# A change to a kernel

A Trainium2 kernel in raw Bass. Each change is traced through the code before it is run; then its result is given, and at the end why.

## The inputs

From the reference program:

~~~python
D_MODEL = 1024
BATCH = 1
SEQ = 2048
DEPTH = 2
DEC_BATCH = 8
DEC_SEQ = 8
PAST_LEN = 2048
PAGE_SIZE = 128
HEAD_DIM = 64
MIX_DIM = D_MODEL
M_HEADS = MIX_DIM // (4 * HEAD_DIM)
R_HEADS = MIX_DIM // (4 * HEAD_DIM)
A_HEADS = MIX_DIM // (2 * HEAD_DIM)
A_KV_HEADS = A_HEADS // 4
M_DIM = M_HEADS * HEAD_DIM
R_DIM = R_HEADS * HEAD_DIM
A_DIM = A_HEADS * HEAD_DIM
A_KV_DIM = A_KV_HEADS * HEAD_DIM
WINDOW = 128
CHUNK = 128
N_BUCKETS = 32
REL_MAX_DIST = 128
ROPE_BASE = 10000.0
NORM_EPS = 1e-6
IN_SPLITS = (M_DIM, M_DIM, M_DIM, M_DIM, M_DIM, M_HEADS, M_HEADS,
             R_DIM, R_DIM, R_DIM, R_DIM,
             A_DIM, A_KV_DIM, A_KV_DIM, A_DIM)
IN_COLS = 5 * M_DIM + 2 * M_HEADS + 4 * R_DIM + 2 * A_DIM + 2 * A_KV_DIM
kernel_name = "hybrid_mlstm_retention_swa_step"
_drawn_inputs = setup_inputs
def setup_inputs(seed: int = 0) -> dict:
    key = jax.random.key(seed)
    ks = jax.random.split(key, 18)
    nrm = jax.random.normal
    f32 = jnp.float32
    gate_base = jnp.stack([jnp.zeros((M_HEADS,), f32), jnp.linspace(3.0, 6.0, M_HEADS, dtype=f32)])
    return {
        "x_prompt": nrm(ks[0], (BATCH, SEQ, D_MODEL), f32),
        "x_sample": nrm(ks[1], (DEC_BATCH, DEC_SEQ, D_MODEL), f32),
        "state_mlstm_C": 0.5 * nrm(ks[2], (DEPTH, DEC_BATCH, M_HEADS, HEAD_DIM, HEAD_DIM), f32),
        "state_mlstm_n": 0.5 * nrm(ks[3], (DEPTH, DEC_BATCH, M_HEADS, HEAD_DIM), f32),
        "state_mlstm_m": 0.5 * nrm(ks[4], (DEPTH, DEC_BATCH, M_HEADS), f32),
        "state_ret_S": 0.5 * nrm(ks[5], (DEPTH, DEC_BATCH, R_HEADS, HEAD_DIM, HEAD_DIM), f32),
        "cache_win_k": nrm(ks[6], (DEPTH, DEC_BATCH, WINDOW, A_KV_HEADS, HEAD_DIM), f32),
        "cache_win_v": nrm(ks[7], (DEPTH, DEC_BATCH, WINDOW, A_KV_HEADS, HEAD_DIM), f32),
        "norm_gain": 1.0 + 0.01 * nrm(ks[8], (DEPTH, D_MODEL), f32),
        "w_in": nrm(ks[9], (DEPTH, D_MODEL, IN_COLS), f32) * D_MODEL ** -0.5,
        "mlstm_gate_bias": gate_base[None] + 0.1 * nrm(ks[10], (DEPTH, 2, M_HEADS), f32),
        "mlstm_norm_gain": 1.0 + 0.01 * nrm(ks[11], (DEPTH, M_DIM), f32),
        "ret_norm_gain": 1.0 + 0.01 * nrm(ks[12], (DEPTH, R_DIM), f32),
        "attn_sinks": 0.5 * nrm(ks[13], (DEPTH, A_HEADS), f32),
        "rel_bias_table": 0.5 * nrm(ks[14], (N_BUCKETS, A_HEADS), f32),
        "w_out": nrm(ks[15], (DEPTH, MIX_DIM, D_MODEL), f32) * MIX_DIM ** -0.5,
        "final_norm_gain": 1.0 + 0.01 * nrm(ks[16], (D_MODEL,), f32),
    }
def setup_inputs(seed=0):
    import zlib
    import numpy as np
    out = dict(_drawn_inputs(seed))
    spreads = {}
    factors = {'norm_gain': 2.835,
     'mlstm_norm_gain': 8.0,
     'ret_norm_gain': 23.487,
     'attn_sinks': 29.943,
     'final_norm_gain': 32.587}
    for name, (base, spread) in spreads.items():
        noise = np.random.default_rng([zlib.crc32(name.encode()), seed]).standard_normal(out[name].shape)
        drawn = base * np.exp(spread * noise) if base else spread * noise
        out[name] = __import__('jax').numpy.asarray(drawn.astype(out[name].dtype))
    for name, factor in factors.items():
        out[name] = (out[name] * factor).astype(out[name].dtype)
    return out
~~~

## The kernel

This version passes the check below. Parts that the changes do not touch are left out, as marked.

~~~python
from contextlib import ExitStack
import numpy as np
import concourse.bass as bass
from concourse import mybir
F32, F16, I32 = mybir.dt.float32, mybir.dt.float16, mybir.dt.int32
ALU = mybir.AluOpType
ACT = mybir.ActivationFunctionType
AX = mybir.AxisListType
D_MODEL, SEQ, DEPTH = 1024, 2048, 2
DEC_BATCH, DEC_SEQ, PAST_LEN = 8, 8, 2048
HD, P = 64, 128
M_HEADS = R_HEADS = 4
# ... lines 13 to 21 left out
MASKED = -1e30
# ... lines 23 to 26 left out
AQ, AK, AV, AZ = 2312, 2824, 2952, 3080
IN_COLS = 3592
BLOCK = {"gates": (MZ, RQ), "mqk": (MQ, MV), "mvo": (MV, MZ), "rqk": (RQ, RV), "rvz": (RV, AQ),
         "akv": (AK, AZ), "aq": (AQ, AK), "az": (AZ, IN_COLS)}
ORDER = ["gates", "mqk", "mvo", "rqk", "rvz", "akv", "aq", "az"]
SAMPLE_ORDER = ["gates", "rqk", "rvz", "akv", "aq", "az", "mqk", "mvo"]
NBLK = len(ORDER)
EARLY = 3
# ... lines 35 to 40 stand in the diff
    at, out = 0, {}
    for name, width in parts:
# ... lines 43 to 53 left out
def shape_constants():
    f = np.float32
    c = np.zeros((P, N128), f)
    def put(name, a):
        lo, hi = C128[name]
        a = np.asarray(a, f).reshape(len(a), -1)
        c[:len(a), lo:hi] = a
# ... lines 61 to 83 left out
    def row(name, a):
        lo, hi = C4[name]
        r[:, lo:hi] = a
# ... lines 87 to 111 left out
def build(nc, A, O):
    ctx = ExitStack()
    with ctx:
        part = [""]
        def sb(name, shape, scope=ctx, dtype=F32):
            return scope.enter_context(nc.sbuf_tensor(name + part[0], shape, dtype))
# ... lines 118 to 125 left out
        class Chain:
            def __init__(self, name, steps):
                self.sem, self.steps, self.k = sem(name), steps, 0
            def begin(self, eng, rnd):
                self.eng, self.base, self.k = eng, rnd * self.steps, 0
            def step(self, ins):
# ... lines 132 to 134 left out
            def end(self):
                assert self.k == self.steps, (self.sem, self.k)
# ... lines 137 to 140 left out
        W = sb("W", [P, KT * IN_COLS])
# ... lines 142 to 159 left out
        def const(name, rows=P):
            lo, hi = C128[name]
            return k128[0:rows, lo:hi]
        def const4(name):
            lo, hi = C4[name]
            return k4[:, lo:hi]
        ident = const("ident")
        T01 = ctx.enter_context(nc.psum_tensor("T01", [P, 1024], F32))
        J01 = ctx.enter_context(nc.psum_tensor("J01", [P, 1024], F32))
        W03 = ctx.enter_context(nc.psum_tensor("W03", [P, 2048], F32))
        T = [T01[:, 0:512], T01[:, 512:1024]]
# ... lines 171 to 181 left out
        def load_w(eng, layer, b):
            lo, hi = BLOCK[b]
# ... lines 184 to 265 left out
        def seen(event, layer):
            o = order_of[event]
            return o.sem, layer * len(o.events) + o.events.index(event) + 1
        S = {name: sem("s_" + name) for name in ["x", "loaded", "vnew", "stored"]}
# ... lines 270 to 272 left out
        C = {n: sem("c_" + n) for n in ["max_ready", "max_stored", "max_loaded", "scale_ready", "t", "hi", "lo_dve",
# ... lines 274 to 285 left out
        def sample_part_in(layer, scope):
# ... lines 287 to 304 left out
            qkM = sb("qkM_s", [P, 4, TS], scope)
# ... lines 306 to 323 left out
            ge = ge_all[0:TS, :]
# ... lines 325 to 352 left out
            with nc.Block() as block:
# ... lines 354 to 409 left out
                def _(pool):
                    for j, b in enumerate(SAMPLE_ORDER):
                        w = BLOCK[b][1] - BLOCK[b][0]
                        for k in range(1, KT, 2):
                            i = KT * (NBLK * layer + j) + k
                            pool.wait_ge(C["hi"], i + 1)
                            nc.gpsimd.tensor_tensor(pair[b][:, k, 1, :], wt[:, i % TRING, 0:w], pair[b][:, k, 0, :],
                                                    ALU.subtract).then_inc(C["lo_pool"], 1)
# ... lines 418 to 430 left out
                def _(pe):
# ... lines 432 to 450 left out
                    nc.tensor.transpose(T[0][0:4, TS:2 * TS], PS[:, MF:MF + 4], idt).then_inc(raised("gate_psum"), 1)
# ... lines 452 to 462 left out
                    last_mm.then_inc(raised("mqk_psum"), 1)
# ... lines 464 to 537 left out
                    last_mm.then_inc(raised("r_out_psum"), 1)
# ... lines 539 to 569 left out
                def _(act):
# ... lines 571 to 582 left out
                    nc.scalar.activation(xy, xl, ACT.Exp, scale=-0.5).then_inc(raised("x_rstd"), 1)
# ... lines 584 to 586 left out
                    def evac(i):
                        b = SAMPLE_ORDER[i]
                        act.wait_ge(s_proj, NBLK * layer + i + 1)
                        lo, hi = BLOCK[b]
                        src = J[i % 2][0:TS, 0:hi - lo]
                        scale = out_scale[0:TS, IDX[b]:IDX[b] + 1]
                        def cp(dst, src):
                            return nc.scalar.activation(dst, src, ACT.Copy, scale=scale)
                        if b == "mvo":
                            cp(vaug[:, :, 0:HD], heads(src[:, 0:256]))
                            cp(PS[:, MO:MZ], src[:, 256:512]).then_inc(s_evac, 1)
# ... lines 598 to 600 left out
                        else:
                            cp(PS[:, lo:hi], src).then_inc(s_evac, 1)
                    def scaled(n):
# ... lines 604 to 611 left out
                        nc.scalar.activation(wt[:, i % TRING, 0:region[b].shape[2]], region[b][:, k, :], ACT.Copy,
                                             scale=gs[:, j, k:k + 1]).then_inc(C["t"], 1)
                    scaled(0)
                    for n in range(NBLK * KT):
# ... lines 616 to 620 left out
                        nc.scalar.copy(pair[b][:, k, 0, :], wt[:, i % TRING, 0:region[b].shape[2]]).then_inc(C["hi"], 1)
# ... lines 622 to 624 left out
                    nc.scalar.activation(ge[:, 768:1280], PS[:, AZ:IN_COLS], ACT.Exp, scale=-1.0).then_inc(raised("gexp_z"), 1)
# ... lines 626 to 628 left out
                    nc.scalar.activation(ge[:, 0:256], PS[:, MO:MZ], ACT.Exp, scale=-1.0).then_inc(raised("gexp_o"), 1)
# ... lines 630 to 634 left out
                    nc.scalar.activation(rln, rex, ACT.Ln, bias=1.0).then_inc(raised("rows_ln"), 1)
                    act.wait_ge(*seen("aqk_psum", layer))
                    act.wait_ge(s_evac, NBLK * L1)
                    act.wait_ge(*seen("mqk_psum", layer))
                    nc.scalar.copy(qkM[:].rearrange("p k t -> p (k t)"), B[3][:, 0:256]).then_inc(raised("mqk"), 1)
# ... lines 640 to 642 left out
                    nc.scalar.activation(rE4, rE4, ACT.Exp).then_inc(raised("rows_exp"), 1)
# ... lines 644 to 654 left out
                    nc.scalar.copy(qkR[:].rearrange("p k t -> p (k t)"), T[1][:, 0:256]).then_inc(raised("rqk"), 1)
                    act.wait_ge(*seen("nback_psum", layer))
                    nc.scalar.copy(nb8[:], T[0][0:DEC_BATCH, 0:256]).then_inc(raised("nback"), 1)
                    act.wait_ge(*seen("h_var", layer))
                    act_s.step(nc.scalar.activation(hl, hvar, ACT.Ln))
                    nc.scalar.activation(hy, hl, ACT.Exp, scale=-0.5).then_inc(raised("h_rstd"), 1)
                    act_s.end()
                @block.vector
                def _(dve):
# ... lines 664 to 708 left out
                    for j in range(NBLK):
                        b = SAMPLE_ORDER[j]
                        for k in range(0, KT, 2):
# ... lines 712 to 714 left out
                            dve.wait_ge(C["hi"], i + 1)
                            V.tensor_tensor(pair[b][:, k, 1, :], wt[:, i % TRING, 0:region[b].shape[2]],
                                            pair[b][:, k, 0, :], ALU.subtract).then_inc(C["lo_dve"], 1)
# ... lines 718 to 735 left out
                    st(V.scalar_tensor_tensor(rlf, rf, 0.0, rln, ALU.min, ALU.subtract))
                    st(V.tensor_tensor_scan(rb, const4("keep"), rlf, 0.0, ALU.mult, ALU.add))
                    st(V.tensor_tensor(rA, ri, rb, ALU.subtract))
# ... lines 739 to 743 left out
                    V.tensor_tensor(by_seq(rE2), mrow[:].unsqueeze(2).to_broadcast([4, DEC_BATCH, DEC_SEQ]), by_seq(rM),
                                    ALU.subtract)
                    V.tensor_tensor(by_seq(rE4), by_seq(rA), ends(rM), ALU.subtract)
# ... lines 747 to 761 left out
                    st(V.tensor_scalar(ge[:, 0:256], ge[:, 0:256], 1.0, None, ALU.add))
                    st(V.reciprocal(ge[:, 0:256], ge[:, 0:256]))
# ... lines 764 to 773 left out
                    for i in range(2):
                        st(V.tensor_tensor(sk[:, 2 * i:2 * i + 2], sk2, mx[:, 2 * i:2 * i + 2], ALU.subtract))
                    V.tensor_scalar(mx, mx, -1.0, None, ALU.mult).then_inc(raised("max"), 1)
                    dve.wait_ge(*seen("tok_psum", layer))
                    st(V.tensor_copy(tok[:, 16:32], T[0][:, 16:32]))
                    st(V.tensor_copy(tok[0:TS, 0:16], T[0][0:TS, 0:16]))
                    V.tensor_tensor(EM, heads(T[1][0:TS, 0:256]), const("mask_s", TS).unsqueeze(1)
# ... lines 781 to 805 left out
                    for i in range(8):
# ... lines 807 to 812 left out
                        if i == 3:
# ... lines 814 to 818 left out
                            st(V.reciprocal(dn, dn))
# ... lines 820 to 833 left out
                    dve.wait_ge(*seen("r_out_psum", layer))
# ... lines 835 to 839 left out
                    st(V.tensor_tensor(HH[:, 0:256], HH[:, 0:256], ge[:, 0:256], ALU.mult))
# ... lines 841 to 848 left out
                    V.tensor_copy(pT[:].rearrange("p t r -> p (t r)"), T[1])
                    V.tensor_copy(pTn.rearrange("p t r -> p (t r)"), T[0][0:DEC_SEQ, :]).then_inc(raised("pT"), 1)
                    dve.wait_ge(*seen("probs", layer))
                    st(V.tensor_tensor(rden, rs, es, ALU.add))
                    st(V.reciprocal(rden, rden))
# ... lines 854 to 858 left out
                    V.tensor_tensor(mix[:, 0:512], HH[:], ge[:, 256:768], ALU.mult)
                    dve.wait_ge(*seen("oT_psum", layer))
                    st(V.tensor_tensor(mix[:, 512:1024], B[0][0:TS, :], ge[:, 768:1280], ALU.mult))
# ... lines 862 to 872 left out
        names = ["x_loaded", "rope_loaded", "mixmr_stored", "mixa_stored", "x_var", "x_rstd", "u_ready",
                 "uT_psum", "uT_hi", "uT_ready",
                 "aqk_psum", "qA_ready", "kA_ready", "kprev_ready", "vprev_ready",
                 "scores_psum", "scores_read", "max_ready", "probs_ready", "pT_psum", "pTa_ready", "pTb_ready",
                 "o_psum", "o_read", "mixa_ready", "proj_done", "proj_evac",
# ... lines 878 to 884 stand in the diff
        c_head = Chain("dve_head", 10)
        c_rows = Chain("dve_rows", 6)
# ... lines 887 to 905 left out
        def prompt_part_in(layer, scope):
            uT = sb("uT", [P, 2, KT, CHUNK], scope, F16)
            PB = sb("PB", [P, IN_COLS], scope)
# ... lines 909 to 914 left out
            qkM = sb("qkM", [P, 4, P], scope)
            qkR = sb("qkR", [P, 4, P], scope)
            EM = sb("EM", [P, 4, P], scope)[:]
            WR = sb("WR", [P, 4, P], scope)[:]
# ... lines 919 to 924 stand in the diff
            mixa = sb("mixa", [P, 512], scope)
# ... lines 926 to 950 left out
                return W03[:, 512:1536].rearrange("p (o r) -> p o r", o=2)[:, :, 0:2 * width]
# ... lines 952 to 957 stand in the diff
            N0 = layer * CHUNKS
# ... lines 959 to 966 left out
            with nc.Block() as block:
                @block.sync
                def _(sp):
                    NE = N0 + CHUNKS
                    def store_states():
                        sp.wait_ge(E["m_out_read"], NE)
                        sp.wait_ge(E["r_out_read"], NE)
# ... lines 974 to 983 left out
                        for name, col in (("win_k_p", AK), ("win_v_p", AV)):
                            sp.dma_start(O[name][layer, 0].rearrange("w k d -> w (k d)"), PB[:, col:col + P]
                                         ).then_inc(prompt_stored, 16)
                    def unit(n, c, attn, project, more):
# ... lines 988 to 992 left out
                        if attn:
# ... lines 994 to 1000 left out
                        if not project:
                            store_states()
                        if attn:
# ... lines 1004 to 1016 left out
                def _(pe):
# ... lines 1018 to 1034 left out
                    def unit(n, c, attn, project, more):
                        if attn:
                            pe.wait_ge(E["proj_evac"], NBLK * n)
                            pe.wait_ge(E["rqk_ready"], n)
                            pe.wait_ge(E["wR_ready"], n)
                            for t in range(4):
                                TR(B[0][:, t * P:(t + 1) * P], PB[:, AQ + t * P:AQ + (t + 1) * P], ident)
                            TR(B[1][:, 0:P], PB[:, AK:AK + P], ident).then_inc(E["aqk_psum"], 1)
                        if project:
                            pe.wait_ge(E["uT_ready"], n + 1)
                            project_block(n, "gates")
                        if attn:
                            pe.wait_ge(E["qA_ready"], n)
                            pe.wait_ge(E["kA_ready"], n)
                            pe.wait_ge(E["r_out_read"], n)
                            if attn == "full":
                                pe.wait_ge(E["kprev_ready"], n - 1)
                            lo = P if attn == "first" else 0
                            for t in range(4):
                                for kv in range(A_KV):
                                    bank = W03[:, 1024:2048] if kv == 0 else W03[:, 0:1024]
                                    mm = MM(bank[:, t * 256 + lo:t * 256 + 256], qTA[64 * kv:64 * kv + 64, t, :],
                                            kTA[64 * kv:64 * kv + 64, lo:256], start=True, stop=True)
                                    if t == 3:
                                        mm.then_inc(E["scores_psum"], 1)
                        if project:
                            project_block(n, "mqk")
                            pe.wait_ge(E["proj_evac"], NBLK * n + 1)
                            TR(T[0][0:4, 0:P], PB[:, MI:MI + 4], ident)
                            TR(T[0][0:4, P:2 * P], PB[:, MF:MF + 4], ident).then_inc(E["rows_psum"], 1)
                            project_block(n, "mvo")
                            pe.wait_ge(E["proj_evac"], NBLK * n + 2)
                            for t in range(4):
                                mm = TR(T[1][:, t * P:(t + 1) * P], PB[:, t * P:(t + 1) * P], ident)
                            mm.then_inc(E["mqk_psum"], 1)
                        if project:
                            project_block(n, "rqk")
                        if attn:
                            pe.wait_ge(E["probs_ready"], n)
                            pe.wait_ge(E["scores_read"], 2 * n)
                            for kv in range(A_KV):
                                for t in range(4):
                                    for s in range(1 if attn == "first" else 0, 2):
# ... lines 1078 to 1080 left out
                        if project:
                            pe.wait_ge(E["rows_ready"], n + 1)
                            pe.wait_ge(E["mqk_ready"], n + 1)
                            MM(T[1], const4("ones"), NB.rearrange("h g t -> h (g t)"), start=True, stop=True)
                            MM(T[0][:, P:P + 2], const4("parity"), dR, start=True, stop=True)
                            TR(T[0][:, 0:P], rowsP[:], ident).then_inc(E["tok_psum"], 1)
                            project_block(n, "rvz")
                        if attn:
                            pe.wait_ge(E["pTa_ready"], n)
                            pe.wait_ge(E["pTb_ready"], n)
                            if attn == "full":
                                pe.wait_ge(E["vprev_ready"], n - 1)
                            for h in range(A_HEADS):
                                kv = slice(HD * (h // 4), HD * (h // 4) + HD)
                                o = B[0][:, h * HD:(h + 1) * HD]
                                if attn == "full":
                                    MM(o, pT[:, h, 0, :], vprev[:, kv], start=True, stop=False)
                                mm = MM(o, pT[:, h, 1, :], PB[:, AV:AV + P][:, kv], start=(attn == "first"), stop=True)
                            mm.then_inc(E["o_psum"], 1)
                        if project:
                            pe.wait_ge(E["mqk_ready"], n + 1)
                            wait(pe, E["m_out_read"], n)
                            for i in range(PAIRS):
                                for h in (2 * i, 2 * i + 1):
                                    MM(odd_bank(h)[:, i * P:(i + 1) * P], qkM[half(h), 2 + i, :], qkM[half(h), i, :],
                                       start=True, stop=True)
                                for h in (2 * i, 2 * i + 1):
                                    mm = MM(odd_bank(h)[:, 256 + 65 * i:321 + 65 * i], qkM[half(h), i, :],
# ... lines 1109 to 1120 left out
                            if attn:
                                pe.wait_ge(E["o_read"], n)
                            for t in range(4):
                                mm = TR(B[0][:, t * P:(t + 1) * P], PB[:, RQ + t * P:RQ + (t + 1) * P], ident)
# ... lines 1125 to 1128 left out
                            wait(pe, E["r_out_read"], n)
# ... lines 1130 to 1140 left out
                            pe.wait_ge(E["wR_ready"], n + 1)
                            pe.wait_ge(E["kt_ready"], n + 1)
                            pe.wait_ge(E["m_out_read"], n + 1)
                            for h in range(R_HEADS):
                                MM(B[3][:, h * HD:(h + 1) * HD], WR[:, slot(h), :], PB[:, RV + h * HD:RV + (h + 1) * HD],
                                   start=True, stop=True)
                            for h in range(R_HEADS):
                                mm = MM(B[3][half(h), 256 + HD * (h // 2):320 + HD * (h // 2)], kt[:, h * HD:(h + 1) * HD],
                                        PB[:, RV + h * HD:RV + (h + 1) * HD], start=True, stop=True)
                            mm.then_inc(E["r_out_psum"], 1)
                    over_chunks(pe, unit)
                @block.scalar
                def _(act):
                    cp, af = nc.scalar.copy, nc.scalar.activation
                    def evac(n, b):
                        i = IDX[b]
                        lo, hi = BLOCK[b]
                        act.wait_ge(E["proj_done"], NBLK * n + i + 1)
                        src = J[i % 2][:, 0:hi - lo]
                        scale = out_scale[:, i:i + 1]
                        def cp(dst, src):
                            return af(dst, src, ACT.Copy, scale=scale)
                        if b == "mvo":
                            cp(vaug[:, :, 0:HD], heads(src[:, 0:256]))
                            cp(PB[:, MO:MZ], src[:, 256:512]).then_inc(E["proj_evac"], 1)
                        elif b == "aq":
                            cp(PB[:, lo:hi].rearrange("p (t k d) -> p k t d", t=4, k=2),
                               src.rearrange("p (k t d) -> p k t d", t=4, k=2)).then_inc(E["proj_evac"], 1)
                        else:
                            cp(PB[:, lo:hi], src).then_inc(E["proj_evac"], 1)
                    def first_norm(n):
                        c_actn.begin(act, n)
                        act.wait_ge(E["x_var"], n + 1)
                        c_actn.step(af(xl, xv, ACT.Ln))
# ... lines 1175 to 1180 stand in the diff
                            for i in range(2):
                                af(half_k(0, i), T[i], ACT.Copy, scale=U_SCALE).then_inc(E["uT_hi"], 1)
                        if attn:
                            act.wait_ge(E["proj_evac"], NBLK * n)
                            wait(act, E["mixa_ready"], n - 1)
                            af(ge[:, 768:1280], PB[:, AZ:IN_COLS], ACT.Exp, scale=-1.0).then_inc(E["gexp_a"], 1)
                            act.wait_ge(E["aqk_psum"], n)
                            cp(qTA[:].rearrange("p k t -> p (k t)"), B[0]).then_inc(E["qA_ready"], 1)
                        if project:
                            wait(act, E["gates_m"], n)
                            evac(n, "gates")
                        if attn:
                            c_acth.begin(act, n - 1)
                            act.wait_ge(E["h_var"], n)
# ... lines 1195 to 1204 stand in the diff
                            for h in range(A_HEADS):
                                op = af(sc[:, h, lo:], sc[:, h, lo:], ACT.Exp, bias=mx[:, h:h + 1], accum_out=rs[:, h:h + 1])
                            op.then_inc(E["probs_ready"], 1)
                        if project:
                            act.wait_ge(E["rows_abs"], n + 1)
                            af(rex, rab, ACT.Exp).then_inc(E["act_rows"], 1)
                            act.wait_ge(E["act_rows"], n + 1)
                            af(rln, rex, ACT.Ln, bias=1.0).then_inc(E["rows_ln"], 1)
# ... lines 1213 to 1215 left out
                            act.wait_ge(E["rows_scan"], n + 1)
                            af(rE2, rM, ACT.Exp, bias=mprev, scale=-1.0)
# ... lines 1218 to 1229 stand in the diff
                            cp(pT[:, 0:4, lo:, :], W03[:, 0:1024].rearrange("p (h s q) -> p h s q", h=4, s=2)[:, :, lo:, :]
                               ).then_inc(E["pTa_ready"], 1)
# ... lines 1232 to 1241 stand in the diff
                            af(ge[:, 512:768], PB[:, RZ:AQ], ACT.Exp, scale=-1.0).then_inc(E["gexp_r"], 1)
                            if attn:
                                act.wait_ge(E["vprev_ready"], n)
# ... lines 1245 to 1251 stand in the diff
                            evac(n, "az")
                    over_chunks(act, unit)
                @block.vector
                def _(dve):
# ... lines 1256 to 1261 left out
                    def norm_rows(n):
                        c_norm.begin(dve, n)
                        st = c_norm.step
# ... lines 1265 to 1276 left out
                    def unit(n, c, attn, project, more):
                        if project:
                            dve.wait_ge(E["uT_psum"], n + 1)
                            for i in range(2):
                                dve.wait_ge(E["uT_hi"], 2 * n + 1 + i)
                                op = V.scalar_tensor_tensor(half_k(1, i), T[i], U_SCALE, half_k(0, i), ALU.mult, ALU.subtract)
                            op.then_inc(E["uT_ready"], 1)
                        if attn:
                            dve.wait_ge(E["aqk_psum"], n)
                            if attn == "full":
# ... lines 1287 to 1289 left out
                            st = c_head.step
                            HR = HH[:, 256:512]
                            dve.wait_ge(E["r_out_psum"], n)
                            st(V.tensor_tensor(by_parity(heads(HR)), parity_banks(256, HD), by_parity(bc(const("inter"), HD)),
                                               ALU.mult))
                            V.tensor_tensor(HR, HR, B[3][:, 0:256], ALU.add)
                            for p in range(PAIRS):
                                op = V.scalar_tensor_tensor(SR[:, p], SR[:, p], const("full")[:, p:p + 1],
                                                            B[3][:, 256 + HD * p:320 + HD * p], ALU.mult, ALU.add)
                            op.then_inc(E["r_out_read"], 1)
                            dve.wait_ge(E["r_out_read"], n)
                            dve.wait_ge(E["h_ready"], n)
                            st(V.tensor_reduce(hsum, heads(HH[:], 8), AX.X, ALU.add))
                            st(V.tensor_scalar(hsum, hsum, -1.0 / HD, None, ALU.mult))
                            st(V.tensor_tensor(heads(HH[:], 8), heads(HH[:], 8), bc(hsum, HD), ALU.add))
# ... lines 1305 to 1311 stand in the diff
                                bank = W03[:, 1024:2048] if kv == 0 else W03[:, 0:1024]
                                V.scalar_tensor_tensor(sc[:, 4 * kv:4 * kv + 4, lo:], heads(bank)[:, :, lo:], QK_SCALE,
                                                       bias[:, 4 * kv:4 * kv + 4, lo:], ALU.mult, ALU.add
# ... lines 1315 to 1317 left out
                            at = c_attn.step
                            at(V.tensor_reduce(mx, sc[:, :, lo:], AX.X, ALU.max))
                            at(V.tensor_tensor(mx, mx, sink[:], ALU.max))
                            at(V.tensor_tensor(sk, sink[:], mx, ALU.subtract))
# ... lines 1322 to 1327 left out
                        if project:
                            c_rows.begin(dve, n)
                            rs_ = c_rows.step
                            dve.wait_ge(E["rows_psum"], n + 1)
                            V.tensor_scalar(ri, T[0][0:4, 0:P], gbias[:, 0:1], None, ALU.add)
                            rs_(V.tensor_scalar(rf, T[0][0:4, P:2 * P], gbias[:, 1:2], None, ALU.add))
                            V.scalar_tensor_tensor(rab, rf, -1.0, rf, ALU.mult, ALU.min).then_inc(E["rows_abs"], 1)
                            dve.wait_ge(E["rows_ln"], n + 1)
                            rs_(V.scalar_tensor_tensor(rlf, rf, 0.0, rln, ALU.min, ALU.subtract))
                            rs_(V.tensor_tensor_scan(rb, const4("ones"), rlf, 0.0, ALU.mult, ALU.add))
                            rs_(V.tensor_tensor(rA, ri, rb, ALU.subtract))
# ... lines 1339 to 1343 left out
                                            ).then_inc(E["rows_scan"], 1)
                            c_rows.end()
# ... lines 1346 to 1353 stand in the diff
                                          W03[:, 1024:2048].rearrange("p (h s q) -> p h s q", h=4, s=2)[:, :, lo:, :]
                                          ).then_inc(E["pTb_ready"], 1)
                        if project:
                            dve.wait_ge(E["tok_psum"], n + 1)
                            V.tensor_copy(tok[:], T[0][:, 0:160].rearrange("p (q c) -> p q c", c=32)[:, :, 0:4])
                            V.tensor_tensor(EM, heads(T[1]), const("mask").unsqueeze(1).to_broadcast([P, 4, P]),
# ... lines 1360 to 1362 left out
                            x8, t1, t2 = heads(PB[:, RQ:RV], 8), heads(rt1, 8), heads(rt2, 8)
                            c_rope.begin(dve, n)
                            V.tensor_tensor(t1, x8, ropet[:, 0:HD].unsqueeze(1).to_broadcast([P, 8, HD]), ALU.mult)
                            for s in range(2):
                                a, b = 32 * s, 32 * (1 - s)
                                c_rope.step(V.tensor_tensor(t2[:, :, a:a + 32], x8[:, :, b:b + 32],
                                                            ropet[:, HD + a:HD + a + 32].unsqueeze(1)
                                                            .to_broadcast([P, 8, 32]), ALU.mult))
                            c_rope.end()
                            V.tensor_tensor(x8, t1, t2, ALU.add).then_inc(E["rope_ready"], 1)
# ... lines 1373 to 1378 stand in the diff
                            at(V.reciprocal(rden, rden))
                            c_attn.end()
# ... lines 1381 to 1384 left out
                        if project:
                            dve.wait_ge(E["mS_psum"], n + 1)
                            dve.wait_ge(E["em_ready"], n + 1)
                            V.scalar_tensor_tensor(slots(EM), slot_banks(P), QK_SCALE, slots(EM),
                                                   ALU.mult, ALU.mult).then_inc(E["wM_ready"], 1)
# ... lines 1390 to 1396 stand in the diff
                            c_mout.begin(dve, n)
                            mo = c_mout.step
# ... lines 1399 to 1407 left out
                            mo(V.reciprocal(dn, dn))
                            mo(V.tensor_tensor(nu[:, :, 0:HD], nu[:, :, 0:HD], bc(dn, HD), ALU.mult))
                            c_mout.end()
                            if attn:
# ... lines 1412 to 1417 stand in the diff
                                dve.wait_ge(w_out_loaded, 16 * (layer + 1))
                                c_wo.begin(dve, layer)
                                c_wo.step(V.tensor_reduce(wo_max8, w_out_sb, AX.X, ALU.max, apply_absolute_value=True))
# ... lines 1421 to 1432 stand in the diff
                    G = nc.gpsimd
                    one = const("one").to_broadcast([P, P])
                    def load_w_out(n):
# ... lines 1436 to 1445 stand in the diff
                            wait(pool, E["mixmr_stored"], 16 * (n - 1))
                            pool.wait_ge(E["gates_m"], n)
# ... lines 1448 to 1455 stand in the diff
                                load_w_out(n)
                        if attn:
# ... lines 1458 to 1467 stand in the diff
                                            ).then_inc(E["gates_r"], 1)
                    over_chunks(pool, unit)
        Q = {n: sem("o_" + n) for n in ["mixT_psum", "mixT_hi", "mixT", "y_psum", "y_added", "y_ready", "var", "rstd", "tok_scale", "mix_scaled"]}
# ... lines 1471 to 1480 left out
        def output_part_in(layer, scope):
# ... lines 1482 to 1512 left out
            def over_tiles(eng, step, counts=lambda t, b, turn: None):
                def one(t):
                    step(t, t % RING, t // RING, TS if t == 0 else P, counts(t, t % RING, t // RING))
                one(0)
                rounds = (TILES - RING - 1) // RING
                with eng.Fori(0, rounds) as i:
                    c = [counts(1 + RING * i + j, (1 + j) % RING, i + (1 + j) // RING) for j in range(RING)]
                    for j in range(RING):
                        step(1 + RING * i + j, (1 + j) % RING, i + (1 + j) // RING, P, c[j])
                for t in range(1 + RING * rounds, TILES):
                    one(t)
            with nc.Block() as block:
# ... lines 1525 to 1534 left out
                def _(sp):
# ... lines 1536 to 1541 left out
                    def step(t, b, turn, rows, c):
# ... lines 1543 to 1555 left out
                    over_tiles(sp, step, counts)
# ... lines 1557 to 1559 left out
                def _(pe):
# ... lines 1561 to 1567 left out
                    def step(t, b, turn, rows, _):
# ... lines 1569 to 1582 left out
                    over_tiles(pe, step)
                loads_mix = nc.scalar
                def ahead(eng, scale, convert, evac, rest):
                    def step(t, b, turn, rows, row):
                        if not isinstance(t, int) or t + 1 < TILES:
                            evac(t + 1, (b + 1) % 2, P, row)
                        if not isinstance(t, int) or t + 2 < TILES:
                            scale(t + 2, (b + 2) % RING, turn + (b + 2) // RING, P)
                        rest(t, b, turn, rows)
                    convert(0, KT // 2)
                    scale(0, 0, 0, TS)
                    convert(KT // 2, KT)
                    scale(1, 1, 0, P)
                    evac(0, 0, TS, CHUNK)
                    over_tiles(eng, step, lambda t, b, turn: keep(eng, (t + 2) * CHUNK) if eng is loads_mix else None)
                @block.scalar
                def _(act):
                    def evac(t, par, rows, row):
                        act.wait_ge(Q["mixT_psum"], K0 + t + 1)
                        wait(act, Q["y_psum"], 2 * (K0 + t - 1))
                        for i in range(2):
                            nc.scalar.copy(mixT[par][:, 0, 4 * i:4 * i + 4, 0:rows], heads4(T[i])[:, :, 0:rows]
# ... lines 1605 to 1607 left out
                    def rest(t, b, turn, rows):
                        if last_layer:
# ... lines 1610 to 1612 left out
                            nc.scalar.activation(y[0:rows], l[0:rows], ACT.Exp, scale=-0.5).then_inc(Q["rstd"], 1)
                            c_outa.end()
                    def scale(t, b, turn, rows):
                        act.wait_ge(Q["tok_scale"], K0 + t + 1)
                        nc.scalar.activation(mixl[b % 2][0:rows, :], mixl[b % 2][0:rows, :], ACT.Copy,
                                             scale=tk[0:rows, 2:3]).then_inc(Q["mix_scaled"], 1)
# ... lines 1619 to 1625 left out
                def _(dve):
# ... lines 1627 to 1664 left out
                    def scale(t, b, turn, rows):
# ... lines 1666 to 1688 left out
                    def convert(first, end):
                        for k in range(first, end):
                            dve.wait_ge(wo_hi_ready, KT * layer + k + 1)
                            V.scalar_tensor_tensor(wo_lo[:, k, :], w_out_sb[:, k, :], wo_s, wo_hi[:, k, :], ALU.mult,
                                                   ALU.subtract).then_inc(wo_lo_ready, 1)
# ... lines 1694 to 1709 left out
def kernel(**inputs):
# ... lines 1711 to 1714 left out
    for name in _INS:
        a = np.ascontiguousarray(inputs[name])
        arrays["in_" + name] = a
        ins[name] = nc.dram_tensor("in_" + name, a.shape, mybir.dt.from_np(a.dtype), kind="ExternalInput").ap()
    for name, a in shape_constants().items():
        arrays["const_" + name] = a
        ins[name] = nc.dram_tensor("const_" + name, a.shape, F32, kind="ExternalInput").ap()
# ... lines 1722 to 1726 left out
~~~

## The check

Each version is built for the chip and then run in the instruction-level simulator with its race detector on. The run must end, and the outputs must be finite and agree with the reference within bounds. A version can fail by a data race, a semaphore race, a deadlock, NaN or inf, wrong values, a read of memory that it has not written, or a refusal by the build. The simulator fills memory that was never written with NaN and refuses most reads of bytes that still belong to an earlier tile. The race detector takes semaphore waits and drains, with what follows from them, as order. Queue order serves between TensorE's matmuls and transposes, except in the row-tile case below; on another engine it does not order a compute instruction's write after an earlier compute instruction's read, whatever the distance. It also counts as data races, when nothing orders them, two engines on one PSUM bank and 32-partition quadrant, reads included; two matmuls from different row tiles of one tiling mode into one bank and quadrant; and two Pool instructions in which different Q7 cores both read or both write the same 16 partitions, the cores being counted from each operand's start partition. A wait on an engine's compute instruction covers its earlier compute instructions. Most reads of SBUF or PSUM bytes last written under another tensor's name are refused, padding included.

## Change 1, to the kernel above

~~~diff
--- before.py
+++ after.py
@@ -35,6 +35,7 @@
 IDX = {b: i for i, b in enumerate(ORDER)}
 U_SCALE = 2.0 ** 10
 EXPONENT = 0x7F800000
+GATE_MAX = 1e30
 TINY = 1e-28
 TOEP = 384
 def layout(parts):
@@ -878,7 +879,7 @@
                  "rows_psum", "rows_abs", "rows_ln", "rows_scan", "rows_exp", "rows_ready", "tok_psum", "em_masked",
                  "em_ready", "mqk_psum", "mqk_ready", "mS_psum", "wM_ready", "m_inter_read", "kw_ready",
                  "m_out_psum", "m_out_read", "rope_ready", "kt_ready", "rqk_psum", "rqk_ready", "rS_psum",
-                 "wR_ready", "r_out_psum", "r_out_read", "gexp_m", "gexp_r", "gexp_a", "ginv_m", "ginv_r", "ginv_a",
+                 "wR_ready", "r_out_psum", "r_out_read", "gexp_m", "gexp_r", "gexp_a", "gate_sums", "gate_firsts", "gate_inverses",
                  "gates_m", "gates_r", "gates_a", "h_ready", "h_var", "h_rstd", "h_normed", "mixmr_ready", "act_rows", "rows_zero"]
         E = {n: sem(n) for n in names}
         c_norm = Chain("dve_norm", 7)
@@ -919,6 +920,7 @@
             kw = sb("kw", [P, 256], scope)
             kt = sb("kt", [P, 256], scope)
             ge = sb("ge", [P, 1280], scope)
+            gr = sb("gr", [P, 1280], scope)
             nu = sb("nu", [P, 4, HD + 1], scope)
             HH = sb("HH", [P, 512], scope)
             mixmr = sb("mixmr", [P, 512], scope)
@@ -952,6 +954,9 @@
             def parity_banks(at, width):
                 return W03[:, 512:1536].rearrange("p (o r) -> p o r", o=2)[:, :, at:at + 2 * width] \
                     .rearrange("p o (i c) -> p o i c", i=2)
+            GATES = {"m": (0, 512), "r": (512, 768), "a": (768, 1280)}
+            def gate_turn(n, which, steps, step):
+                return steps * (3 * n + "mra".index(which)) + step
             def half_k(s, i):
                 return uT[:, s, 4 * i:4 * i + 4, :].rearrange("p k t -> p (k t)")
             x_rows = A["x_prompt"][0] if layer == 0 else x1
@@ -1175,6 +1180,14 @@
                         af(xy, xl, ACT.Exp, scale=-0.5).then_inc(E["x_rstd"], 1)
                         c_actn.end()
                     first_norm(N0)
+                    def gate_log(n, which):
+                        lo, hi = GATES[which]
+                        act.wait_ge(E["gate_sums"], gate_turn(n, which, 1, 1))
+                        af(gr[:, lo:hi], ge[:, lo:hi], ACT.Ln).then_inc(E["gate_firsts"], 1)
+                    def gate_first(n, which):
+                        lo, hi = GATES[which]
+                        act.wait_ge(E["gate_firsts"], gate_turn(n, which, 2, 1))
+                        af(gr[:, lo:hi], gr[:, lo:hi], ACT.Exp, scale=-1.0).then_inc(E["gate_firsts"], 1)
                     def unit(n, c, attn, project, more):
                         if project:
                             act.wait_ge(E["uT_psum"], n + 1)
@@ -1195,10 +1208,12 @@
                             c_acth.step(af(hl, hvar, ACT.Ln))
                             af(hy, hl, ACT.Exp, scale=-0.5).then_inc(E["h_rstd"], 1)
                             c_acth.end()
+                            gate_log(n - 1, "a")
                         if project:
                             wait(act, E["kw_ready"], n)
                             evac(n, "mqk")
                         if attn:
+                            gate_first(n - 1, "a")
                             act.wait_ge(E["max_ready"], n)
                             af(es, sk, ACT.Exp)
                             lo = P if attn == "first" else 0
@@ -1218,12 +1233,12 @@
                             af(rE3, rmt, ACT.Exp, scale=-1.0)
                             cp(cA, rA)
                             af(rE4, rA, ACT.Exp, bias=nML).then_inc(E["rows_exp"], 1)
+                            act.wait_ge(E["mqk_psum"], n + 1)
+                            cp(qkM[:].rearrange("p k t -> p (k t)"), T[1]).then_inc(E["mqk_ready"], 1)
                             act.wait_ge(E["proj_evac"], NBLK * n + 3)
                             if attn:
                                 act.wait_ge(E["mixmr_ready"], n)
                             af(ge[:, 0:512], PB[:, MO:MI], ACT.Exp, scale=-1.0).then_inc(E["gexp_m"], 1)
-                            act.wait_ge(E["mqk_psum"], n + 1)
-                            cp(qkM[:].rearrange("p k t -> p (k t)"), T[1]).then_inc(E["mqk_ready"], 1)
                         if attn:
                             act.wait_ge(E["pT_psum"], 2 * n - 1)
                             lo = 1 if attn == "first" else 0
@@ -1232,10 +1247,12 @@
                         if project:
                             wait(act, E["kt_ready"], n)
                             evac(n, "rqk")
+                            gate_log(n, "m")
                             act.wait_ge(E["em_masked"], n + 1)
                             for h in range(M_HEADS):
                                 op = af(EM[:, slot(h), :], EM[:, slot(h), :], ACT.Exp, bias=tA[:, h:h + 1])
                             op.then_inc(E["em_ready"], 1)
+                            gate_first(n, "m")
                             wait(act, E["gates_r"], n)
                             evac(n, "rvz")
                             act.wait_ge(E["proj_evac"], NBLK * n + 5)
@@ -1245,7 +1262,9 @@
                             evac(n, "akv")
                             act.wait_ge(E["rqk_psum"], n + 1)
                             cp(qkR[:].rearrange("p k t -> p (k t)"), B[0]).then_inc(E["rqk_ready"], 1)
+                            gate_log(n, "r")
                             evac(n, "aq")
+                            gate_first(n, "r")
                             if more:
                                 first_norm(n + 1)
                             wait(act, E["gates_a"], n)
@@ -1305,7 +1324,6 @@
                             st(V.tensor_tensor(sq, HH[:], HH[:], ALU.mult))
                             st(V.tensor_reduce(hvar, heads(sq, 8), AX.X, ALU.add))
                             V.tensor_scalar(hvar, hvar, 1.0 / HD, EPS, ALU.mult, ALU.add).then_inc(E["h_var"], 1)
-                            gate_inverse(n - 1, "a", 768, 1280)
                             lo = P if attn == "first" else 0
                             for kv in range(A_KV):
                                 dve.wait_ge(E["scores_psum"], 2 * n - 1 + kv)
@@ -1346,8 +1364,8 @@
                             dve.wait_ge(E["rows_exp"], n + 1)
                             V.tensor_copy(mprev, rmt[:, P - 1:P])
                             V.tensor_scalar(dR, const4("pair"), rE2[:, P - 1:P], None, ALU.mult).then_inc(E["rows_ready"], 1)
-                            gate_inverse(n, "m", 0, 512)
                         if attn:
+                            gate_inverse(n - 1, "a")
                             dve.wait_ge(E["pT_psum"], 2 * n)
                             lo = 1 if attn == "first" else 0
                             V.tensor_copy(pT[:, 4:8, lo:, :],
@@ -1373,6 +1391,7 @@
                             dve.wait_ge(E["em_masked"], n + 1)
                             V.scalar_tensor_tensor(heads(kw[:]), heads(PB[:, MK:MV]), QK_SCALE, bc(tE4, HD),
                                                    ALU.mult, ALU.mult).then_inc(E["kw_ready"], 1)
+                            gate_inverse(n, "m")
                         if attn:
                             dve.wait_ge(E["probs_ready"], n)
                             at(V.tensor_tensor(rden, rs, es, ALU.add))
@@ -1390,7 +1409,6 @@
                             V.tensor_tensor(by_parity(nu[:]), parity_banks(256, HD + 1),
                                             by_parity(bc(tE2, HD + 1)), ALU.mult
                                             ).then_inc(E["m_inter_read"], 1)
-                            gate_inverse(n, "r", 512, 768)
                             dve.wait_ge(E["rope_ready"], n + 1)
                             V.tensor_tensor(heads(kt[:]), heads(PB[:, RK:RV]), bc(const("tail"), HD), ALU.mult
                                             ).then_inc(E["kt_ready"], 1)
@@ -1412,6 +1430,7 @@
                                 dve.wait_ge(E["mixmr_ready"], n)
                             V.tensor_tensor(heads(HH[:, 0:256]), nu[:, :, 0:HD], heads(ge[:, 0:256]), ALU.mult
                                             ).then_inc(E["h_ready"], 1)
+                            gate_inverse(n, "r")
                             if more:
                                 norm_rows(n + 1)
                             else:
@@ -1421,12 +1440,14 @@
                                 V.tensor_reduce(wo_max, wo_max8, AX.X, ALU.max).then_inc(wo_max_ready, 1)
                             dve.wait_ge(E["rS_psum"], n + 1)
                             V.tensor_tensor(slots(WR), slot_banks(P), slots(heads(const("dmat"))), ALU.mult).then_inc(E["wR_ready"], 1)
-                    def gate_inverse(n, which, lo, hi):
-                        i = "mra".index(which)
-                        dve.wait_ge(E["gexp_" + which], n + 1)
-                        V.tensor_scalar(ge[:, lo:hi], ge[:, lo:hi], 1.0, None, ALU.add).then_inc(E["ginv_" + which], 1)
-                        dve.wait_ge(E["ginv_" + which], 2 * n + 1)
-                        V.reciprocal(ge[:, lo:hi], ge[:, lo:hi]).then_inc(E["ginv_" + which], 1)
+                    def gate_inverse(n, which):
+                        lo, hi = GATES[which]
+                        y, y0 = ge[:, lo:hi], gr[:, lo:hi]
+                        dve.wait_ge(E["gate_firsts"], gate_turn(n, which, 2, 2))
+                        V.tensor_tensor(y, y, y0, ALU.mult).then_inc(E["gate_inverses"], 1)
+                        dve.wait_ge(E["gate_inverses"], gate_turn(n, which, 2, 1))
+                        V.scalar_tensor_tensor(y, y, 2.0, y0, ALU.subtract, ALU.mult, reverse0=True
+                                               ).then_inc(E["gate_inverses"], 1)
                     over_chunks(dve, unit)
                 @block.gpsimd
                 def _(pool):
@@ -1436,10 +1457,14 @@
                         pool.wait_ge(E["proj_done"], NBLK * n + IDX["mvo"] + 1)
                         pool.dma_start(w_out_sb, A["w_out"][layer].rearrange("(k p) n -> p k n", p=P)
                                        ).then_inc(w_out_loaded, 16)
+                    def gate_sum(n, which):
+                        lo, hi = GATES[which]
+                        pool.wait_ge(E["gexp_" + which], n + 1)
+                        G.tensor_scalar(ge[:, lo:hi], ge[:, lo:hi], 1.0, GATE_MAX, ALU.add, ALU.min
+                                        ).then_inc(E["gate_sums"], 1)
                     def unit(n, c, attn, project, more):
                         if attn:
-                            pool.wait_ge(E["ginv_a"], 2 * n)
-                            G.tensor_tensor(ge[:, 768:1280], ge[:, 768:1280], PB[:, AZ:IN_COLS], ALU.mult).then_inc(E["gates_a"], 1)
+                            gate_sum(n - 1, "a")
                             pool.wait_ge(E["scores_psum"], 2 * n)
                             G.tensor_tensor(kTA[:, 0:P], kTA[:, P:2 * P], one, ALU.mult).then_inc(E["kprev_ready"], 1)
                             pool.wait_ge(E["h_normed"], n)
@@ -1448,8 +1473,13 @@
                             pool.wait_ge(E["gates_r"], n)
                             G.tensor_tensor(mixmr[:], HH[:], ge[:, 256:768], ALU.mult).then_inc(E["mixmr_ready"], 1)
                         if project:
+                            gate_sum(n, "m")
+                        if attn:
+                            pool.wait_ge(E["gate_inverses"], gate_turn(n - 1, "a", 2, 2))
+                            G.tensor_tensor(ge[:, 768:1280], ge[:, 768:1280], PB[:, AZ:IN_COLS], ALU.mult).then_inc(E["gates_a"], 1)
+                        if project:
                             c_pool.begin(pool, n)
-                            pool.wait_ge(E["ginv_m"], 2 * n + 2)
+                            pool.wait_ge(E["gate_inverses"], gate_turn(n, "m", 2, 2))
                             c_pool.step(G.tensor_tensor(ge[:, 256:512], ge[:, 256:512], PB[:, MZ:MI], ALU.mult))
                             G.tensor_tensor(ge[:, 256:512], ge[:, 256:512], head_g[:, 0:256], ALU.mult).then_inc(E["gates_m"], 1)
                             if not more:
@@ -1458,10 +1488,10 @@
                             pool.wait_ge(E["o_psum"], n)
                             G.tensor_tensor(vprev[:], PB[:, AV:AV + P], one, ALU.mult).then_inc(E["vprev_ready"], 1)
                             pool.wait_ge(E["o_read"], n)
-                            pool.wait_ge(E["gates_a"], n)
                             G.tensor_tensor(mixa[:], mixa[:], ge[:, 768:1280], ALU.mult).then_inc(E["mixa_ready"], 1)
                         if project:
-                            pool.wait_ge(E["ginv_r"], 2 * n + 2)
+                            gate_sum(n, "r")
+                            pool.wait_ge(E["gate_inverses"], gate_turn(n, "r", 2, 2))
                             c_pool.step(G.tensor_tensor(ge[:, 512:768], ge[:, 512:768], PB[:, RZ:AQ], ALU.mult))
                             c_pool.end()
                             G.tensor_tensor(ge[:, 512:768], ge[:, 512:768], head_g[:, 256:512], ALU.mult
~~~

### Trace

Step 1, hunks in order.
- `GATE_MAX = 1e30` is new.
- Semaphores `ginv_m/r/a` become `gate_sums`, `gate_firsts` and `gate_inverses`.
- `gr` [P, 1280] F32 is new, 5120 bytes per partition.
- `GATES` and `gate_turn` are new.
- ACT: `gate_log` and `gate_first` are defined and called for a(n-1), m(n) and r(n). The `qkM` copy moves before the `gexp_m` activation.
- DVE: `gate_inverse` a moves after the rows block, m after `kw`, r after `h_ready`. Its body becomes two products.
- Pool: `gate_sum` is new. The `gates_a` product moves after `gate_sum(n, "m")`. The waits on `ginv_*` are renamed. `pool.wait_ge(E["gates_a"], n)` before the `mixa` product is removed.

Step 2, counts of `gate_sums`. The wait value is 3n+1, 3n+2, 3n+3 for m, r, a. Unit 0 on Pool does m (1) and r (2). Unit 1 does a(0) (3), m(1) (4), r(1) (5). The closing unit n=NE does only a(NE-1), reaching 3·NE. Layer 1 starts at n=CHUNKS with 3·CHUNKS already counted. Each wait names exactly its own increment, and only Pool increments.

Step 3, `gate_firsts`. Values are 2(3n+i)+1 and +2. ACT issues log a, first a, log m, first m, log r, first r. For n=1: a(0) gives 5, 6; m(1) gives 7, 8; r(1) gives 9, 10. Between a log and its first there is only an evacuation or the EM exponentials, which increment other semaphores. `gate_first` waits for its log before reading `gr`, so that ACT read after write holds.

Step 4, `gate_inverses`. DVE order is a(n-1), m(n), r(n), two increments each, by one engine. The second product waits for the first. The counts match. The helper is defined after `unit` but before `over_chunks(dve, unit)` calls it.

Step 5, could `gr` be overwritten while DVE reads it? ACT writes the a range for n-1 after `gate_sums` 3n. Pool issued that sum after its unit n-1 wait on `gate_inverses` for a(n-2), so the old DVE read is done. For m and r Pool likewise waited for the previous inverse before the next sum. All three ranges are ordered through Pool. `gr` is written by the log before its first read.

Step 6, `ge`. `gexp_m` overwrites [0:512] after `mixmr_ready` n; Pool reached that product through `h_normed` n, which follows the DVE `h_ready` read. `gexp_a` waits for `mixa_ready` n-1. The chain exp → `gexp_*` → Pool sum → `gate_sums` → ACT log → `gate_firsts` → DVE covers each handover. `h_ready` reads ge[0:256] after the `mo` steps; their body is unprinted, but the Chain takes `eng` and wraps each instruction.

Step 7, moved `qkM` copy. It waits for `mqk_psum` n+1, which PE raises after its n-1 reads of `qkM`. PE needs the mqk transposes' inputs only at `proj_evac` 8n+2, already done on ACT. No new cycle appears; `mqk_ready` merely comes earlier.

Step 8, is there a cycle through the r gate? ACT's log r needs Pool's sum r, which needs `o_psum`, `o_read` and the inverse of m. DVE's inverse of m needs first m, after `em_masked`, which DVE raised earlier. DVE reaches `o_read` before any r wait. First r follows `evac(n, "aq")`; PE's aq projection is in unprinted lines, but nothing follows the `r_out_psum` block, and those unprinted lines precede `wR_ready` n+1. DVE's inverse r precedes `wR_ready` but blocks only that. For a: Pool's first act is sum a, after `gexp_a`; ACT log a follows; DVE inverse a comes after the rows, which need ACT `rows_exp`, later than first a. Nothing circular is found.

Step 9, values. `ALU.min` caps each sum at 1e30. The Trainium skill's page "ScalarE: Activation LUTs" gives exp an error of up to 165 ULP; one Newton step (2 - y·y0)·y0 squares the relative error, so about 1e-5 shrinks below fp32 rounding. `reverse0=True` makes 2 minus the product. The Pool operands are SBUF only, so they are legal there. The total SBUF sum cannot be formed from the printed lines.

Step 10, the removed wait. The write is `G.tensor_tensor(ge[:, 768:1280], ..., PB[:, AZ:IN_COLS], ALU.mult).then_inc(E["gates_a"], 1)`; the read is `G.tensor_tensor(mixa[:], mixa[:], ge[:, 768:1280], ALU.mult)`. What now orders the read? In a middle unit, say n=5, `project` is true: Pool then issues `c_pool.step(...)`, whose completion wait would cover the earlier gates_a product, and a `gates_m` product. That case is covered as far as the unprinted body of `step` does wait.

Step 11, the last unit, n=NE, `project` false. Pool issues sum a, kprev, mixmr, then waits `gate_inverses` 6n, issues the gates_a product, skips the c_pool block, waits `o_psum` n, issues vprev, waits `o_read` n, issues mixa. Could `o_psum` imply the product? PE waits for `probs_ready`, `pTa_ready`, `pTb_ready` and `vprev_ready` n-1, none after the product. Could `o_read`? None of DVE's printed waits is on `gates_a`; lines 1381-1384 are unprinted. ACT waits for `gates_a` n and `vprev_ready` n only under `project`. So in this unit nothing printed orders the Pool write of ge[768:1280] before the Pool read.

Step 12, does Pool queue order serve? The check grants queue order only between TensorE instructions and otherwise takes waits and drains. The skill's GPSIMD page says that completion does not hold back the next Pool instruction; both operands start at partition 0, so each core reads what it wrote itself, and that page's stale case needs different cores. The check's stated order is stricter, and the intervening vprev product is not a wait. The kernel places own-engine waits even at a distance, as with `dve.wait_ge(E["rope_ready"], n + 1)` before `kt`, and the removed line was the one for this pair.

Step 13, weighing. Counts, handovers, the cycle test and the arithmetic hold. The fault that remains is the missing order in the last unit of layer 0 between the gates_a product and mixa, present on every schedule. The forecast is a data race on `ge`, with the doubt that the detector may accept a same-core Pool read after write with an instruction between.

Verdict before the run: it fails with a data race (chance of passing: 30 in 100).

### Result

The version failed with a data race.

~~~text
RaceCondition: Single-core race (core 0)
READ(ge_0) without proper synchronization with prior op WRITE(ge_0) which is Pool instruction #240, but this READ is only synchronized with Pool instructions through #237.
Prior Instruction I-4188 :  PL TensorTensor wait:S[gate_inverses]>=96 out=[dt.float32@ge_0_set+768:[[1280, 128], [1, 512]]] in=[dt.float32@ge_0_set+768:[[1280, 128], [1, 512]], dt.float32@PB_0_set+3080:[[3592, 128], [1, 512]]] op=AluOpType.mult  update:S[gates_a]++1
Current Instruction I-4192 :  PL TensorTensor wait:S[o_read]>=16 out=[dt.float32@mixa_0_set:[[512, 128], [1, 512]]] in=[dt.float32@mixa_0_set:[[512, 128], [1, 512]], dt.float32@ge_0_set+768:[[1280, 128], [1, 512]]] op=AluOpType.mult  update:S[mixa_ready]++1
~~~

## Trying a fix

Step 11 of the trace found this fault. The write, Pool #240 with `gate_inverses` >= 96, is the `gates_a` product of the closing unit, n = 16; the read, waiting for `o_read` >= 16, is the `mixa` product. Its waits order it only through #237, so `gates_a` must be awaited again.

~~~diff
--- before.py
+++ after.py
@@ -1489,4 +1489,5 @@
                             G.tensor_tensor(vprev[:], PB[:, AV:AV + P], one, ALU.mult).then_inc(E["vprev_ready"], 1)
                             pool.wait_ge(E["o_read"], n)
+                            pool.wait_ge(E["gates_a"], n)
                             G.tensor_tensor(mixa[:], mixa[:], ge[:, 768:1280], ALU.mult).then_inc(E["mixa_ready"], 1)
                         if project:
~~~

The product raises `gates_a` once per chunk, so its count is n when the closing unit reaches `mixa`, and the restored wait orders write before read. It names an earlier Pool increment, so it adds no deadlock and no space. What remains is a second fault hidden by the first: the new handovers of `ge` and `gr`, the earlier `qkM` copy, or a wrong value. The trace found the counts sound, and the run reached the closing unit of layer 0. Chance of passing: 85 in 100.

The patched version passed the check.

The run confirms that, with the restored wait, no further fault shows: it ends, and its outputs agree with the reference. For the check the patch cures the fault, by supplying the order that was missing. It gives up only the change's removal of that line; where `project` is true the wait likely repeats an order already there. No printed line shows another such place. The patched version was not run on a chip.

## Why change 1 failed

The deciding rule, that on Pool queue order does not put a read after an earlier write, comes from the check's text. Before the change, the removed `pool.wait_ge(E["gates_a"], n)` itself protected the pair in every unit with `attn`. The Trainium skill's "GPSIMD Engine Reference" gives the stale read for bytes that a different core wrote; here each core rereads its own partitions.

On a chip. Only the checker objects to this; by the code and the pages no harm to the result on a chip follows (not run).

The trace in hindsight. The forecast was right, and by the real cause; steps 11 and 12 decided it, and they hold. One sentence of step 8 is too strong by the code: DVE's inverse r does not block only `wR_ready`, since `norm_rows(n + 1)` also stands behind it, and ACT's `first_norm(n + 1)` waits for its `x_var`. ACT issues first r before that wait, so no cycle follows.

Step 10's cover for middle units and step 6's remark on the `mo` steps rested on unprinted Chain lines; step 8's freedom from a cycle rested on left-out projection and `o_read` lines.

The failing run settles step 13's doubt: the detector does not accept a same-core Pool read after write with another product between. That the first report comes in the closing unit supports step 10 for the earlier units. The patched version ran to its end in both layers, which bears out the counts and step 8's freedom from a cycle. Its outputs kept within the bounds, which supports step 9 for these inputs without measuring its error estimate.

To carry over. When a wait by an engine other than TensorE on its own semaphore is removed, look for another wait or drain before the read from which the write's completion follows, directly or through other engines, in every variant of the unit, above all the closing one where the `project` blocks and their waits are skipped.
